# A change to a kernel

A Trainium2 kernel in Tile. Each change is traced through the code before it is run; then its result is given, and at the end why.

## The inputs

From the reference program:

~~~python
D_MODEL = 1024
BATCH = 1
SEQ = 1024
DEPTH = 1
EPS = 1e-6
SSM_WIDTH = 512
SSM_GROUP = 16
SSM_GROUPS = SSM_WIDTH // SSM_GROUP
SSM_STATE = 64
DT_MIN = 1e-3
DT_MAX = 1e-1
NSA_HEADS = 8
NSA_KV_HEADS = 2
GQA_RATIO = NSA_HEADS // NSA_KV_HEADS
HEAD_DIM = 64
NSA_WIDTH = NSA_HEADS * HEAD_DIM
KV_WIDTH = NSA_KV_HEADS * HEAD_DIM
CMP_LEN = 32
CMP_STRIDE = 16
CMP_HIDDEN = 256
SLC_LEN = 64
N_SEL = 16
N_LOCAL = 2
WINDOW = 512
Q_BLOCK = 128
BIG = 1e4
REL_BUCKETS = 32
REL_MAX_DIST = 128
D_FF = -(-8 * D_MODEL // (3 * 256)) * 256
IN_SIZES = [SSM_WIDTH, NSA_WIDTH] + [KV_WIDTH] * 6 + [3 * NSA_HEADS, 2 * D_MODEL]
IN_COLS = sum(IN_SIZES)
IN_SPLITS = [int(v) for v in np.cumsum(IN_SIZES)[:-1]]
kernel_name = "hybrid_s5_nsa_gated_block"
~~~

The reference program's inputs, by name, type and shape:

~~~text
x: float32 [1, 1024, 1024]
norm_mix_g: float32 [1, 1024]
w_in: float32 [1, 1024, 3864]
ssm_a_re: float32 [1, 32, 64]
ssm_a_im: float32 [1, 32, 64]
ssm_log_dt: float32 [1, 32]
ssm_b_re: float32 [1, 32, 64, 16]
ssm_b_im: float32 [1, 32, 64, 16]
ssm_c_re: float32 [1, 32, 16, 64]
ssm_c_im: float32 [1, 32, 16, 64]
ssm_d: float32 [1, 512]
ssm_w_glu: float32 [1, 512, 512]
w_up_ssm: float32 [1, 512, 1024]
cmp_pos_k: float32 [1, 32, 64]
cmp_pos_v: float32 [1, 32, 64]
cmp_w1_k: float32 [1, 2048, 256]
cmp_w2_k: float32 [1, 256, 64]
cmp_w1_v: float32 [1, 2048, 256]
cmp_w2_v: float32 [1, 256, 64]
rel_bias: float32 [32, 8]
w_up_nsa: float32 [1, 512, 1024]
w_out: float32 [1, 1024, 1024]
norm_ffn_g: float32 [1, 1024]
w_ffn_gate: float32 [1, 1024, 2816]
w_ffn_up: float32 [1, 1024, 2816]
w_ffn_down: float32 [1, 2816, 1024]
norm_final_g: float32 [1024]
~~~

## The kernel

This version passes the check below. Parts that the changes do not touch are left out, as marked.

~~~python
import math
import numpy as np
import concourse.bass as bass
import concourse.tile as tile
from concourse import mybir
F32 = mybir.dt.float32
FR = mybir.dt.float32r
I32 = mybir.dt.int32
AF = mybir.ActivationFunctionType
OP = mybir.AluOpType
PSUM = bass.MemoryType.PSUM
DRAM = bass.MemoryType.DRAM
P = 128
D = 1024
S = 1024
KD = D // P
FF = 2816
NF = FF // P
# ... lines 19 to 21 left out
GB = G // NB
Q0, KC0, VC0, KS0, VS0, KW0, VW0, GN0, GA0 = 512, 1024, 1152, 1280, 1408, 1536, 1664, 1792, 1816
NCMP = 63
# ... lines 25 to 31 left out
NPOW = 9
def run(gen, n=None):
    while n is None or n > 0:
        if next(gen, "end") == "end":
            return False
        n = None if n is None else n - 1
    return True
def beside(main, side, rate=1.0):
    debt, alive = 0.0, True
    for _ in main:
        debt += rate
        while alive and debt >= 1:
            debt -= 1
            alive = next(side, "end") != "end"
class Nothing:
# ... lines 47 to 49 left out
        return self
    def __getitem__(self, i):
        return self
    def __setitem__(self, i, v):
        pass
class Weights:
    SIZE = 1024
    def __init__(self, K, order):
# ... lines 58 to 67 stand in the diff
            K.nc.sync.dma_start(t, src)
# ... lines 69 to 75 stand in the diff
            lo = self.hl.tile([P, nk, nc_], FR, name="wl", tag="wl")
# ... lines 77 to 82 stand in the diff
        self.split(self.nu + s)
        self.load(self.nu + n)
    def next(self, name, r0, nk, c0, nc_, eng=("pool", "dve")):
        u = (name, r0, nk, c0, nc_, eng)
        if self.order is None:
            self.seen.append(u)
            return Nothing(), Nothing()
        assert self.order[self.nu] == u, (self.nu, u)
        self.split(self.nu + 2)
# ... lines 92 to 97 stand in the diff
        self.dry = order is None
        self.order = order
    def pool(self, name, bufs=1, side="left", space=None):
        if space is None:
            return self.tc.alloc_tile_pool(name=name, bufs=bufs, side=side)
        return self.tc.alloc_tile_pool(name=name, bufs=bufs, space=space)
    def ap(self, t, off, dims):
        return t if self.dry else bass.AP(tensor=t.tensor, offset=t.offset + off, ap=dims)
    def bank(self, tag):
        if self.ps is None:
            return self.tps.tile([P, 512], F32, name="T", tag="T")
        return self.ps.tile([P, 512], F32, name=tag, tag=tag, bufs={"a": 4, "b": 2, "c": 2}[tag])
    def mm3(self, ps, w, x, nk, wc, xc, wk=0, xk=0, start=True, stop=True):
        mm = self.nc.tensor.matmul
        for k in range(nk):
            yield
            a, b = w[0][:, wk + k, wc], w[1][:, wk + k, wc]
            c, d = x[0][:, xk + k, xc], x[1][:, xk + k, xc]
            mm(ps, a, c, start=start and k == 0, stop=False, skip_group_check=True)
            mm(ps, a, d, start=False, stop=False, skip_group_check=True)
            mm(ps, b, c, start=False, stop=stop and k == nk - 1, skip_group_check=True)
    def split(self, hi, lo, src, hi_eng="pool", lo_eng="dve"):
        nc = self.nc
        if hi_eng == "pool":
            nc.gpsimd.tensor_scalar(hi, src, 1.0, 1.0, op0=OP.mult, op1=OP.mult)
        elif hi_eng == "act":
            nc.scalar.copy(hi, src)
        else:
            nc.vector.tensor_copy(hi, src)
        (nc.gpsimd if lo_eng == "pool" else nc.vector).tensor_tensor(lo, src, hi, op=OP.subtract)
    def broadcast_row(self, pool, name, src):
        t = pool.tile([P, D], F32, name=name)
        self.nc.sync.dma_start(t, self.ap(src, 0, [[0, P], [1, D]]))
        self.nc.gpsimd.tensor_scalar(t, t, -0.5, 1.0, op0=OP.mult, op1=OP.mult)
        return t
    def rstd(self, pool, ss):
        nc, n = self.nc, ss.shape[1] if not self.dry else 1
        t = pool.tile([P, 4, n], F32, name="rstd", tag=f"rstd{n}", bufs=4)
        v, r, a, y = (t[:, i, :] for i in range(4))
        nc.scalar.activation(a, ss, AF.Sqrt, scale=1.0 / D, bias=self.eps)
        nc.vector.tensor_scalar(v, ss, 1.0 / D, EPS, op0=OP.mult, op1=OP.add)
        nc.vector.reciprocal(r, a)
        if n == 1:
            nc.vector.scalar_tensor_tensor(a, r, v, r, op0=OP.mult, op1=OP.mult)
        else:
            nc.vector.tensor_tensor(a, r, r, op=OP.mult)
            nc.vector.tensor_tensor(a, a, v, op=OP.mult)
        nc.vector.scalar_tensor_tensor(y, a, 3.0, r, op0=OP.subtract, op1=OP.mult)
        return y
    def norm(self, pool, x, g, name, eng, bufs=2, between=None):
        nc = self.nc
        ss = pool.tile([P, 1], F32, name="ss", tag="ss", bufs=4)
        xn = pool.tile([P, D], F32, name=name, tag=name, bufs=bufs)
        nc.scalar.activation(xn, x, AF.Square, accum_out=ss)
        if between:
            between()
        self.scaled(xn, x, self.rstd(pool, ss), g, eng)
        return xn
    def scaled(self, o, x, r, g, eng):
        nc = self.nc
        if eng == "dve":
            nc.vector.scalar_tensor_tensor(o, x, r, g, op0=OP.mult, op1=OP.mult)
        else:
            nc.gpsimd.tensor_scalar(o, x, r, 1.0, op0=OP.mult, op1=OP.mult)
            nc.gpsimd.tensor_tensor(o, o, g, op=OP.mult)
    def transposed(self, tags, xs, hi, lo, tt):
        nc = self.nc
        for h in range(2):
            ps = self.bank(tags[h])
            for k in range(4):
                nc.tensor.transpose(ps[:, k * P:k * P + P], xs[:, (4 * h + k) * P:(4 * h + k + 1) * P],
                                    self.ident)
            v = ps.rearrange("p (k t) -> p k t", k=4)
            o = slice(4 * h, 4 * h + 4), slice(tt * P, tt * P + P)
            nc.scalar.copy(hi[:, o[0], o[1]], v)
            nc.vector.tensor_tensor(lo[:, o[0], o[1]], v, hi[:, o[0], o[1]], op=OP.subtract)
    def constants(self):
        nc, A = self.nc, self.A
# ... lines 176 to 181 left out
        self.ident = t[:, 0:128]
# ... lines 183 to 190 left out
        self.gates = p.tile([P, 8, 24], F32, name="gates")
    def more_constants(self):
        self.nc.sync.dma_start(self.cst[:, 128:], self.A["consts"][:, 128:874])
    def head(self):
        nc, A = self.nc, self.A
        pool = self.pool("xin")
        xs, xt = {}, {}
        def load(tt):
            xt[tt] = pool.tile([P, D], F32, name="xt", tag="xt", bufs=6)
            nc.sync.dma_start(xt[tt], A["x"][tt * P:(tt + 1) * P, :])
        one = pool.tile([P, 1], F32, name="one")
# ... lines 202 to 208 left out
        wr = pool.tile([P, KD, 280], F32, name="vwr")
        src = A["w_in"].rearrange("(k p) c -> p k c", p=P)
        for at, c0, n in ((0, VS0, 128), (128, VW0, 128), (256, GN0, 24)):
# ... lines 212 to 234 left out
        wh, wl = (pool.tile([P, KD, 280], FR, name=n) for n in ("vwh", "vwl"))
        def norm(tt):
            between = (lambda: nc.scalar.activation(g[:, 512:D], b, AF.Copy, scale=-0.5)) if tt == 0 else None
            xs[tt] = self.norm(pool, xt.pop(tt), g, "xn", "dve", 3, between)
# ... lines 239 to 243 left out
        def v(tt):
            tok = slice(tt * P, tt * P + P)
            t = self.bank("a")
            for k in range(KD):
                a, b = self.h[0][:, k, tok], self.h[1][:, k, tok]
                o = t[:, 0:280]
                nc.tensor.matmul(o, a, wh[:, k, :], start=k == 0, stop=False)
                nc.tensor.matmul(o, a, wl[:, k, :], start=False, stop=False)
                nc.tensor.matmul(o, b, wh[:, k, :], start=False, stop=k == KD - 1)
            e = pool.tile([P, 4, 2, 64], FR, name="vev", tag="vev", bufs=2)
            f = t[:, 0:256].rearrange("p (a d) -> p a d", d=64)
            nc.scalar.copy(e[:, :, 0, :], f)
            nc.vector.tensor_tensor(e[:, :, 1, :], f, e[:, :, 0, :], op=OP.subtract)
            nc.vector.tensor_copy(self.gates[:, tt, :], t[:, 256:280])
            nc.sync.dma_start(self.vd[tt * P:tt * P + P, :],
                              e.rearrange("p a h d -> p (a h d)").bitcast(F32))
        for tt in range(8):
# ... lines 261 to 272 left out
        gf = self.gates.rearrange("p t c -> p (t c)")
# ... lines 274 to 314 left out
        nc, A = self.nc, self.A
# ... lines 316 to 341 left out
        nc, V, GP, AC = self.nc, self.nc.vector, self.nc.gpsimd, self.nc.scalar
# ... lines 343 to 372 left out
        are, aim = q[:, 0:32], q[:, 32:64]
# ... lines 374 to 376 left out
        V.tensor_tensor(ar, are, dt, op=OP.mult)
        V.tensor_tensor(th, aim, dt, op=OP.mult)
        yield
        k = x("k", P, 32)
        V.tensor_scalar(k, th, INV2PI, MAGIC, op0=OP.mult, op1=OP.add)
        V.tensor_scalar(k, k, MAGIC, None, op0=OP.subtract)
# ... lines 383 to 388 left out
        V.tensor_scalar(rr, th, INV2PI, None, op0=OP.mult)
# ... lines 390 to 393 left out
        V.tensor_scalar(self.rl, rhr, INV2PI, None, op0=OP.mult)
# ... lines 395 to 397 left out
        bc = lambda a: a[:, :, None].to_broadcast([P, 32, n])
        e = x("e", P, 32, n)
        V.tensor_tensor(e, mv, bc(ar), op=OP.mult)
# ... lines 401 to 407 left out
        V.tensor_scalar(th2, ar, 0.5, None, op0=OP.mult)
        AC.activation(th2, th2, AF.Tanh)
        turn, ta, tb = x("turn", P, 32, n), x("ta", P, 32, n), x("tb", P, 32, n)
# ... lines 411 to 413 left out
        AC.activation(sn, turn, AF.Sin, scale=TWO_PI)
        AC.activation(turn, turn, AF.Abs)
        AC.activation(cs, turn, AF.Sin, scale=-TWO_PI, bias=self.halfpi)
        sh = x("sh", P, 32)
        AC.activation(sh, th, AF.Sin, scale=0.5)
        self.pr, self.pi = t("pr", P, 32, n), t("pi", P, 32, n)
        V.tensor_tensor(self.pr, mag, cs, op=OP.mult)
        V.tensor_tensor(self.pi, mag, sn, op=OP.mult)
# ... lines 422 to 425 left out
        V.tensor_tensor(em, th2, u1, op=OP.mult)
        V.tensor_tensor(em, em, cs[:, :, 1], op=OP.mult)
        V.scalar_tensor_tensor(sh, sh, -2.0, sh, op0=OP.mult, op1=OP.mult)
        V.tensor_tensor(em, em, sh, op=OP.add)
        im = self.pi[:, :, 1]
        den, u2 = x("den", P, 32), x("u2", P, 32)
        V.tensor_tensor(den, are, are, op=OP.mult)
        V.tensor_tensor(u2, aim, aim, op=OP.mult)
        V.tensor_tensor(den, den, u2, op=OP.add)
# ... lines 435 to 437 left out
        V.tensor_tensor(u1, em, are, op=OP.mult)
        V.tensor_tensor(u2, im, aim, op=OP.mult)
        V.tensor_tensor(u1, u1, u2, op=OP.add)
        V.tensor_tensor(kr, u1, den, op=OP.mult)
        V.tensor_tensor(u1, im, are, op=OP.mult)
        V.tensor_tensor(u2, em, aim, op=OP.mult)
        V.tensor_tensor(u1, u1, u2, op=OP.subtract)
        V.tensor_tensor(ki, u1, den, op=OP.mult)
        krs, kis = x("krs", P, 32), x("kis", P, 32)
        V.tensor_scalar(krs, kr, self.sgn, None, op0=OP.mult)
        V.tensor_scalar(kis, ki, self.sgn, None, op0=OP.mult)
# ... lines 449 to 452 left out
        V.tensor_tensor(self.Bp, bst, b3(kr), op=OP.mult)
        GP.tensor_tensor(w, bsw, b3(kis), op=OP.mult)
        V.tensor_tensor(self.Bp, self.Bp, w, op=OP.add)
        w = x("w2", P, 32, 16)
        V.tensor_tensor(self.Bq, bsw, b3(krs), op=OP.mult)
        GP.tensor_tensor(w, bst, b3(ki), op=OP.mult)
        V.tensor_tensor(self.Bq, self.Bq, w, op=OP.subtract)
# ... lines 460 to 477 left out
        nc, V = self.nc, self.nc.vector
# ... lines 479 to 482 left out
        V.tensor_scalar(k, k, 127.0, None, op0=OP.min)
        hi = 0.693145751953125
# ... lines 485 to 489 left out
        V.scalar_tensor_tensor(d, r, 1.0, d, op0=OP.add, op1=OP.mult)
        V.tensor_scalar(i, k, 127.0, 2.0 ** 23, op0=OP.add, op1=OP.mult)
        V.tensor_tensor(out, d, i.bitcast(F32), op=OP.mult)
    def turns(self, eng, x, a, b, m, rh, rl):
        eng.tensor_tensor(a, m, rh, op=OP.mult)
        eng.tensor_tensor(b, m, rl, op=OP.mult)
        eng.tensor_tensor(x, a, b, op=OP.add)
        eng.tensor_scalar(x, x, MAGIC, MAGIC, op0=OP.add, op1=OP.subtract)
        eng.tensor_tensor(a, a, x, op=OP.subtract)
        eng.tensor_tensor(x, a, b, op=OP.add)
        eng.tensor_scalar(x, x, 0.5, -0.5, op0=OP.min, op1=OP.max)
    def s5(self):
        nc, V, GP, AC, T = self.nc, self.nc.vector, self.nc.gpsimd, self.nc.scalar, self.nc.tensor
# ... lines 503 to 508 left out
        pa, pb, kz = t("pa", P, GB, P + 1), t("pb", P, GB, P + 1), t("kz", 16, GB, 15, 16)
# ... lines 510 to 625 left out
        nc, A, V, T = self.nc, self.A, self.nc.vector, self.nc.tensor
# ... lines 627 to 638 left out
        src = [A["cmp_w1_" + kind].rearrange("(e l d) h -> e d l h", e=2, l=16) for kind in "kv"]
# ... lines 640 to 644 left out
        ws = [w1(0), w1(1)]
        for _ in range(6):
# ... lines 647 to 698 left out
        nc, V = self.nc, self.nc.vector
# ... lines 700 to 716 left out
                    sg = pool.tile([P, 512], F32, name="sg", tag="sg", bufs=2)
# ... lines 718 to 722 left out
        parts = [(slice(P * m, P * m + P), slice(512 * h, 512 * h + 512)) for m in range(8) for h in range(2)]
        sgs = []
        def load():
            sg = ev.tile([P, S], F32, name="sga", tag="sga", bufs=3)
            nc.sync.dma_start(sg, self.gd[0][P * len(sgs):P * len(sgs) + P])
            sgs.append(sg)
        for _ in range(2):
# ... lines 730 to 745 left out
    def attention_loads(self, kv, bp, qp):
        nc, V, GP = self.nc, self.nc.vector, self.nc.gpsimd
        dma = nc.sync.dma_start
        self.B = bp.tile([P, 4, 1024], F32, name="B")
# ... lines 750 to 763 left out
        raw = {}
# ... lines 765 to 773 left out
        def load_k(g):
            KS, KW = (kv.tile([P, S], FR, name=n, tag=n, bufs=2) for n in ("KS", "KW"))
# ... lines 776 to 809 left out
    def attention(self, pools, loads, up):
        nc, V, AC, GP, T = self.nc, self.nc.vector, self.nc.scalar, self.nc.gpsimd, self.nc.tensor
# ... lines 812 to 817 left out
        st, PT, O, sums, Ts = {}, {}, {}, {}, {}
        Q = self.Q
        def scores(n):
            g, i, pr, kind, r = units[n]
            KS, KW, KC = self.keys[g]
            big = i >= 4
            s = sps.tile([P, 1024 if big else 512], F32, name="S", tag=f"S{big}")
            def chunk(K, o, k0, w):
                for h in range(2):
                    T.matmul(s[:, o:o + w], Q[g, i][h][:, r, :], K[:, k0:k0 + w], start=h == 0, stop=h == 1,
                             skip_group_check=True)
            K, nk = (KW, P * min(i + 1, 5)) if kind else (KS, P * (i + 1))
# ... lines 830 to 843 left out
            if kind:
                if oc == 512:
                    sc, oc = tps.tile([P, 512], F32, name="T", tag="T"), 0
                w = 64 if oc == 384 else 256
                for h in range(2):
                    T.matmul(sc[:, oc:oc + w], Q[g, i][h][:, r, :], KC[:, 0:w], start=h == 0, stop=h == 1,
                             skip_group_check=True)
            st[n] = (s, o, nk, sc, oc)
        def biased(n):
# ... lines 853 to 856 left out
            at = 640 if big else 512
            p = pp.tile([P, 1024 if big else 640], F32, name="P", tag=f"P{big}", bufs=4)
# ... lines 859 to 865 left out
            if n % 2 == 0:
                sums[n // 2] = small.tile([P, 4], F32, name="sum", tag="sum", bufs=4)
            st[n] = (m, p, nk, at)
        def softmax(n):
            g, i, pr, kind, r = units[n]
            m, p, nk, at = st[n]
# ... lines 872 to 874 left out
            pc = p[:, at:at + NCMP]
            if kind:
                AC.activation(pc, pc, AF.Exp, bias=m[:, 1:2], scale=-1.0, accum_out=sm(1))
                if i == 0:
                    V.scalar_tensor_tensor(pc, pc, 1.0, self.m_cmp0, op0=OP.mult, op1=OP.mult,
                                           accum_out=sm(1))
        def scale(n):
# ... lines 882 to 886 left out
            for j in range(2):
                g, i, pr, _, r = units[n + j]
                m, p, nk, at = st[n + j]
                c, q = j * (1 + kind), (4 * g + r) * 3
                gate = lambda x: self.gates[:, i, q + x:q + x + 1]
# ... lines 892 to 895 left out
        def transpose(n):
            g, i, pr, kind, r = units[n]
            m, p, nk, at = st.pop(n)
# ... lines 899 to 905 left out
            hi, lo = PT[key]
            parts = []
# ... lines 908 to 912 left out
        def turn(n, j):
            p, cc, oh, ol = Ts[n][j]
            t = tps.tile([P, 4, P], F32, name="T", tag="T")
            for x, c in enumerate(cc):
                T.transpose(t[:, x, :], p[:, c:c + P], self.ident)
            AC.copy(oh, t[:, 0:len(cc), :])
            V.tensor_tensor(ol, t[:, 0:len(cc), :], oh, op=OP.subtract)
        def values(key):
            g, i, pr, kind = key
            hi, lo = PT.pop(key)
# ... lines 923 to 930 left out
            for c, v in chunks:
                for x in (hi, lo):
                    T.matmul(o, v, x[:, c].rearrange("p r q -> p (r q)"),
                             start=pr == 0 and kind == 0 and c == 0 and x is hi, stop=False,
                             skip_group_check=True)
        def result(g, i):
            f = small.tile([P, 2, 256], FR, name="of", tag="of", bufs=2)
            AC.copy(f, O[g, i])
            O[g, i] = O[g, i], f
        def output(g, i):
            o, f = O.pop((g, i))
            for e in range(2):
                T.matmul(o[:, e, :], self.J[:, e, :], f[:, e, :], start=False, stop=e == 1,
                         skip_group_check=True)
# ... lines 945 to 953 left out
        def start(n):
# ... lines 955 to 970 left out
            if n == 1:
                run(up, 1)
            biased(n)
        left = [(8, 0, 2), (49, 2, 3), (65, 5, 3)]
        def collect(n):
            while left and n >= left[0][0]:
                load_v(1, *left.pop(0)[1:])
# ... lines 978 to 981 left out
        for n, t in enumerate(place):
# ... lines 983 to 986 left out
                later(t + self.SCALE, scale, n - 1)
            later(t + self.TILES, transpose, n)
            parts = (min(i + 1, 5) + 4) // 4 if kind else (i + 4) // 4
            for j in range(parts):
                later(t + self.TURN[j], turn, n, j)
            if n % 4 >= 2:
                later(t + self.VALUES, collect, n)
                if pr and kind:
# ... lines 995 to 1001 stand in the diff
            for h in range(2):
                self.split(o[h][0][:, k], o[h][1][:, k], self.oT[k // 2][:, k % 2, 512 * h:512 * h + 512],
                           ("pool", "act")[(k + h) % 2], "dve")
        parts = [(m, h) for m in range(8) for h in range(2)]
        ld = []
        def load():
            m, h = parts[len(ld)]
            rows, t = slice(P * m, P * m + P), slice(512 * h, 512 * h + 512)
            sg, pa = (pool.tile([P, 512], F32, name=n, tag=n, bufs=5) for n in ("sgb", "pab"))
            nc.sync.dma_start(sg, self.gd[1, rows, t])
            nc.sync.dma_start(pa, self.pad[rows, t])
            ld.append((sg, pa))
        def merged(ps, m, h):
            t = slice(512 * h, 512 * h + 512)
            sg, pa = ld[2 * m + h]
            V.tensor_tensor(sg, ps, sg, op=OP.mult)
            V.tensor_tensor(sg, sg, pa, op=OP.add)
            self.split(m_[0][:, m, t], m_[1][:, m, t], sg, "dve", "pool")
            if len(ld) < 16:
# ... lines 1021 to 1027 stand in the diff
            for kk in range(0, 4, 2) if n == 0 else (None,):
                for i, h, b in ps:
                    c = slice(P * i, P * i + P)
                    if kk is None:
                        run(self.mm3(b, w, o[h], 4, c, slice(0, 512)))
                    else:
# ... lines 1034 to 1220 stand in the diff
        nc = self.nc
        self.dp = self.pool("dp", space=DRAM)
        self.qd = self.dram("qd", 2, 512, S)
        self.kd = self.dram("kd", 2, 2, P, S)
        self.vd = self.dram("vd", S, 512)
        self.cd = self.dram("cd", 2, P, S)
        self.gd = self.dram("gd", 2, D, S)
        self.zd = self.dram("zd", 4, P, 8, P)
        self.ud = self.dram("ud", 512, 8, P)
        self.kcd = self.dram("kcd", 2, 64, 126)
        self.vcd = self.dram("vcd", 2, NCMP, P)
        self.bd = self.dram("bd", 8, P, 384)
        self.pad = self.dram("pad", D, S)
        self.cpool = self.pool("consts")
        self.W = W = Weights(self, self.order)
        hp = self.pool("hp", side="right")
        self.h = [hp.tile([P, KD, S], FR, name=n) for n in ("hhi", "hlo")]
        self.ps = self.pool("ps", space=PSUM)
# ... lines 1239 to 1241 left out
        ev = self.pool("ev", 2, side="right")
        self.s5p = self.pool("s5p", side="right")
        up = self.pool("up", side="right")
        self.ut = up.tile([P, G, P], F32, name="ut")
# ... lines 1246 to 1251 left out
        W.ahead(2, 4)
        def along(side, rate):
            debt = 0.0
            while run(side, 1):
                debt += rate
                while debt >= 1:
# ... lines 1258 to 1268 left out
        def rest():
            yield from self.compress(gp)
            yield from self.glu(gp)
        side = rest()
        beside(proj, side, 0.459)
        run(side)
        gp.release()
        ev.release()
        hp.release()
        oTp = self.pool("oTp", side="right")
        self.oT = [oTp.tile([P, 2, S], F32, name=f"oT{g}") for g in range(2)]
        kv, bp, qp = (self.pool(n, b, side="right") for n, b in (("kv", 1), ("bp", 1), ("qp", 4)))
        ev = self.pool("aev", 6)
        loads = load_q, load_k, load_v, load_vc, load_bias, make_bias = self.attention_loads(kv, bp, qp)
        up = self.up_a(ev)
        run(up, 1)
# ... lines 1285 to 1288 left out
        run(up, 6)
        run(up, 4)
        make_bias(0)
        run(up, 2)
        self.ps.release()
        pp, small = (self.pool(n, b, side="right") for n, b in (("pp", 4), ("small", 1)))
        sps, tps, ops = (self.pool(n, b, space=PSUM) for n, b in (("sps", 1), ("tps", 3), ("ops", 2)))
        self.ptp, self.ps, self.tps = None, None, tps
        def ready():
            if self.ptp is None:
                run(up)
                ev.release()
                ap.release()
                self.ptp = self.pool("ptp", 1)
            return self.ptp
        self.attention((pp, ready, small, sps, tps, ops), loads, up)
        for p in (ops, tps, sps, self.ptp, small, pp, qp, bp, kv):
            p.release()
# ... lines 1307 to 1327 stand in the diff
        self.dp.release()
def _bucket(n):
    n = np.maximum(n, 0)
    nf = np.maximum(n, 1).astype(np.float32)
    large = 16 + (np.log(nf / np.float32(16)) / np.float32(math.log(8)) * np.float32(16)).astype(np.int32)
    return np.where(n < 16, n, np.minimum(large, 31))
def _constants():
    f = np.float32
# ... lines 1336 to 1352 left out
_NAMES = ["x", "norm_mix_g", "w_in", "ssm_a_re", "ssm_a_im", "ssm_log_dt", "ssm_b_re", "ssm_b_im",
          "ssm_c_re", "ssm_c_im", "ssm_d", "ssm_w_glu", "w_up_ssm", "cmp_pos_k", "cmp_pos_v",
          "cmp_w1_k", "cmp_w2_k", "cmp_w1_v", "cmp_w2_v", "rel_bias", "w_up_nsa", "w_out",
          "norm_ffn_g", "w_ffn_gate", "w_ffn_up", "w_ffn_down", "norm_final_g"]
# ... lines 1357 to 1362 left out
        arrays[n] = np.ascontiguousarray(a)
    arrays["consts"] = _constants()
    return arrays
def weight_order(A):
    n = Nothing()
    k = Kernel(n, n, A, n, None)
    k.program()
    return k.W.seen
# ... lines 1371 to 1377 stand in the diff
    out = nc.dram_tensor("out_0", (S, D), F32, kind="ExternalOutput").ap()
    order = weight_order(A)
    with tile.TileContext(nc) as tc, tc.manual_schedule():
        Kernel(nc, tc, A, out, order).program()
    r = run_bass_kernel_spmd(nc, [{f"in_{n}": a for n, a in arrays.items()}], core_ids=[0])
    return r.results[0]["out_0"][None]
~~~

## The check

Each version is built for the chip and then run in the instruction-level simulator with its race detector on. The run must end, and the outputs must be finite and agree with the reference within bounds. A version can fail by a data race, a semaphore race, a deadlock, NaN or inf, wrong values, a read of memory that it has not written, or a refusal by the build. The simulator fills memory that was never written with NaN and refuses most reads of bytes that still belong to an earlier tile. Tile gives a tile its slot at its first write; tiles of one tag take their slots in the order in which the code first writes them, while other ready work may be reordered; a deadlock over slots is found when the kernel is built.

## Change 1, to the kernel above

~~~diff
--- before.py
+++ after.py
@@ -58,10 +58,11 @@
         self.K, self.order, self.seen = K, order, []
         self.nl = self.ns = self.nu = 0
         self.loaded, self.done = {}, {}
+        self.limit = None
         self.raw, self.hl = K.pool("wraw", 2), K.pool("whl", 3)
     def load(self, n):
         K = self.K
-        while self.nl < min(n, len(self.order)):
+        while self.nl < self.upto(n):
             name, r0, nk, c0, nc_, _ = self.order[self.nl]
             t = self.raw.tile([P, nk, nc_], F32, name="wr", tag="wr")
             src = K.A[name][r0:r0 + P * nk, c0:c0 + nc_].rearrange("(k p) c -> p k c", p=P)
@@ -69,7 +70,7 @@
             self.loaded[self.nl] = t
             self.nl += 1
     def split(self, n):
-        while self.ns < min(n, len(self.order)):
+        while self.ns < self.upto(n):
             self.load(self.ns + 1)
             _, _, nk, _, nc_, eng = self.order[self.ns]
             hi = self.hl.tile([P, nk, nc_], FR, name="wh", tag="wh")
@@ -77,6 +78,11 @@
             self.K.split(hi, lo, self.loaded.pop(self.ns), *eng)
             self.done[self.ns] = hi, lo
             self.ns += 1
+    def upto(self, n):
+        return min(n, len(self.order) if self.limit is None else self.limit)
+    def until(self, name):
+        if self.order is not None:
+            self.limit = None if name is None else [u[0] for u in self.order].index(name)
     def ahead(self, s, n):
         if self.order is None:
             return
@@ -92,6 +98,146 @@
         self.load(self.nu + 4)
         self.nu += 1
         return self.done.pop(self.nu - 1)
+class Winograd:
+    def __init__(self, K, raw, pool, m, td, sd):
+        self.K, self.raw, self.pool, self.sd, self.late = K, raw, pool, sd, None
+        f = lambda j, h: [x[:, 4 * j:4 * j + 4, 512 * h:512 * h + 512] for x in m]
+        self.B = {1: f(0, 0), 2: f(1, 0), 3: f(1, 1), 4: td[2], 5: f(0, 1), 6: td[0], 7: td[1]}
+        self.mats = [(name, j) for j in range(NF // 2) for name in ("w_ffn_gate", "w_ffn_up")]
+        self.r, self.s, self.w, self.x, self.p = {}, {}, {}, {}, {}
+        self.gates = {}
+    def load(self, n):
+        if n >= len(self.mats):
+            return
+        K, (name, j) = self.K, self.mats[n]
+        ts = []
+        for kh in range(2):
+            t = (K.W.raw if n % 2 else self.raw).tile([P, 4, 256], F32, name="wr", tag="wr")
+            K.nc.sync.dma_start(t, K.A[name][512 * kh:512 * kh + 512, 256 * j:256 * j + 256]
+                                .rearrange("(k p) c -> p k c", p=P))
+            ts.append(t)
+        self.r[n] = lambda i, k: ts[k - 1][:, :, P * (i - 1):P * i]
+    def pair(self, n, a, b, src):
+        W, sh = self.K.W, [P, 2, 4, P]
+        hi, lo = W.hl.tile(sh, FR, name="wh", tag="wh"), W.hl.tile(sh, FR, name="wl", tag="wl")
+        if src is not None and b is not None:
+            self.K.split(hi, lo, src, "act", "dve")
+        else:
+            A = self.r[n]
+            for x, t in enumerate(((1, 1), (1, 2)) if b is not None else ((2, 2),)):
+                self.K.split(hi[:, x], lo[:, x], A(*t), "act", "dve")
+        self.w[n, a] = hi[:, 0], lo[:, 0]
+        if b is not None:
+            self.w[n, b] = hi[:, 1], lo[:, 1]
+    def t1(self, n):
+        if n < len(self.mats):
+            self.pair(n, 1, 2, None)
+    def sums(self, n):
+        if n >= len(self.mats):
+            return
+        GP, A = self.K.nc.gpsimd, self.r[n]
+        s = self.s[n] = self.pool.tile([P, 4, 4, P], F32, name="S", tag="S", bufs=1)
+        o = lambda i: s[:, i]
+        GP.tensor_tensor(o(1), A(2, 1), A(2, 2), op=OP.add)
+        GP.tensor_tensor(o(0), o(1), A(1, 1), op=OP.subtract)
+        GP.tensor_tensor(o(2), A(1, 1), A(2, 1), op=OP.subtract)
+        GP.tensor_tensor(o(3), A(1, 2), o(0), op=OP.subtract)
+    def t2(self, n):
+        if n < len(self.mats):
+            self.pair(n, 6, 5, self.s[n][:, 0:2])
+    def t3(self, n):
+        if n < len(self.mats):
+            self.pair(n, 7, 3, self.s.pop(n)[:, 2:4])
+    def t4(self, n):
+        if n < len(self.mats):
+            self.pair(n, 4, None, None)
+            self.r.pop(n)
+    def product(self, n, i, ps, first=True):
+        (wh, wl), (bh, bl) = self.w.pop((n, i)), self.B[i]
+        mm = self.K.nc.tensor.matmul
+        for k in range(4):
+            mm(ps, wh[:, k], bh[:, k], start=first and k == 0, stop=False, skip_group_check=True)
+            mm(ps, wh[:, k], bl[:, k], start=False, stop=False, skip_group_check=True)
+            mm(ps, wl[:, k], bh[:, k], start=False, stop=k == 3, skip_group_check=True)
+    def tile(self, name, bufs=3):
+        pool = self.pool if name in ("p1", "x11") else self.late
+        return pool.tile([P, 512], F32, name=name, tag=name, bufs=bufs)
+    def p1(self, n):
+        K = self.K
+        x = self.x[n] = K.bank("a")
+        self.product(n, 1, x)
+        p = self.p[n] = self.tile("p1")
+        K.nc.scalar.copy(p, x)
+    def out(self, n, i, h, t):
+        K, (name, j) = self.K, self.mats[n]
+        if name == "w_ffn_gate":
+            K.nc.scalar.activation(t, t, AF.Silu)
+            self.gates[j, i, h] = t
+        else:
+            K.nc.gpsimd.tensor_tensor(t, t, self.gates.pop((j, i, h)), op=OP.mult)
+            K.nc.sync.dma_start(self.sd[2 * j + i][h], t)
+    def p2(self, n):
+        K, (name, j) = self.K, self.mats[n]
+        x = self.x.pop(n)
+        self.product(n, 2, x, first=False)
+        t = self.tile("x11")
+        if name == "w_ffn_gate":
+            K.nc.scalar.activation(t, x, AF.Silu)
+            self.gates[j, 0, 0] = t
+        else:
+            K.nc.vector.tensor_tensor(t, x, self.gates.pop((j, 0, 0)), op=OP.mult)
+            K.nc.sync.dma_start(self.sd[2 * j][0], t)
+    def early(self):
+        self.sums(0)
+        self.p1(0)
+        self.p1(1)
+        self.p2(0)
+        self.p2(1)
+    def rest(self, n, early):
+        K, last = self.K, n + 1 == len(self.mats)
+        V, AC, GP = K.nc.vector, K.nc.scalar, K.nc.gpsimd
+        y = K.bank("b")
+        self.product(n, 6, y)
+        u2 = self.p.pop(n)
+        V.tensor_tensor(u2, u2, y, op=OP.add)
+        if not early:
+            self.p2(n)
+            self.t4(n)
+            self.load(n + 2)
+        z = K.bank("a")
+        self.product(n, 5, z)
+        p5 = self.tile("p5")
+        AC.copy(p5, z)
+        if n:
+            self.t1(n + 1)
+        v = K.bank("b")
+        self.product(n, 7, v)
+        u3 = self.tile("u3")
+        V.tensor_tensor(u3, u2, v, op=OP.add)
+        GP.tensor_tensor(p5, u3, p5, op=OP.add)
+        self.out(n, 1, 1, p5)
+        self.product(n, 3, z, first=False)
+        V.tensor_tensor(u2, u2, z, op=OP.add)
+        self.out(n, 0, 1, u2)
+        if last:
+            self.after()
+        self.t2(n + 1)
+        c = K.bank("c")
+        self.product(n, 4, c)
+        V.tensor_tensor(u3, u3, c, op=OP.add)
+        self.out(n, 1, 0, u3)
+    def run(self, after):
+        self.after = after
+        self.t2(0)
+        for n in range(len(self.mats)):
+            self.t3(n)
+            self.sums(n + 1)
+            if n < 2:
+                self.t4(n)
+                self.load(n + 2)
+            else:
+                self.p1(n)
+            self.rest(n, n < 2)
 class Kernel:
     def __init__(self, nc, tc, A, out, order):
         self.nc, self.tc, self.A, self.out = nc, tc, A, out
@@ -995,7 +1141,7 @@
                     later(t + self.VALUES + self.OUTPUT, output, g, i)
         for t, _, f, a in sorted(steps, key=lambda e: e[:2]):
             f(*a)
-    def up_b(self, pool, m_, x1):
+    def up_b(self, pool, m_):
         nc, V = self.nc, self.nc.vector
         o = [[pool.tile([P, 4, 512], FR, name=f"o{n}{h}") for n in "hl"] for h in range(2)]
         for k in range(4):
@@ -1021,7 +1167,6 @@
                 load()
         for _ in range(5):
             load()
-        self.load_x1(x1)
         for n in range(4):
             w = self.W.next("w_up_nsa", 0, 4, 256 * n, 256, ("act", "dve"))
             ps = [(i, h, self.bank("a")) for i in range(2) for h in range(2)]
@@ -1034,187 +1179,166 @@
                         run(self.mm3(b, w, o[h], 2, c, slice(0, 512), kk, kk, kk == 0, kk == 2))
                     if kk != 0:
                         merged(b, 2 * n + i, h)
-    def load_x1(self, x1):
-        for t in range(4):
-            self.nc.scalar.dma_start(
-                x1[t], self.A["x"][256 * t:256 * t + 256, :].rearrange("(t p) d -> p t d", p=P))
-    def merge(self, pool, m, x1):
-        nc, V, mm = self.nc, self.nc.vector, self.nc.tensor.matmul
+    def merge(self, pool, m, td, xd, ffn):
+        nc, V, AC, GP, mm = self.nc, self.nc.vector, self.nc.scalar, self.nc.gpsimd, self.nc.tensor.matmul
         g = self.broadcast_row(pool, "gffn", self.A["norm_ffn_g"])
-        xns = {}
-        ssq = [pool.tile([P, 2, 4], F32, name=f"ssq{i}") for i in range(4)]
-        scr = pool.tile([P, 256], F32, name="scr")
-        def part(w, kh, tt, banks):
+        x1, xns = {}, {}
+        def load(tt):
+            x1[tt] = pool.tile([P, D], F32, name="x1", tag="x1", bufs=4)
+            nc.scalar.dma_start(x1[tt], self.A["x"][P * tt:P * tt + P, :])
+        def part(w, u, tt, o):
             t = slice(P * tt, P * tt + P)
-            o = banks[tt // 2][:, 256 * (tt % 2):256 * (tt % 2) + 256]
-            for k in range(4):
-                a, b = m[0][:, 4 * kh + k, t], m[1][:, 4 * kh + k, t]
-                st = kh == 0 and k == 0 and tt % 2 == 0
-                mm(o, a, w[0][:, k, :], start=st, stop=False, skip_group_check=True)
-                mm(o, a, w[1][:, k, :], start=False, stop=False, skip_group_check=True)
-                mm(o, b, w[0][:, k, :], start=False, stop=False, skip_group_check=True)
-        def add(tp, q, banks):
-            c = slice(256 * q, 256 * q + 256)
-            o = x1[tp][:, :, c]
-            V.tensor_tensor(o, o, banks[tp].rearrange("p (t c) -> p t c", t=2), op=OP.add)
-            for u in range(2):
-                nc.scalar.activation(scr, x1[tp][:, u, c], AF.Square, accum_out=ssq[tp][:, u, q:q + 1])
-        def norm(tp):
-            ss = pool.tile([P, 2], F32, name="ss2", tag="ss2", bufs=4)
-            V.tensor_reduce(ss, ssq[tp], axis=mybir.AxisListType.X, op=OP.add)
-            r = self.rstd(pool, ss)
-            for u in range(2):
-                xn = xns[2 * tp + u] = pool.tile([P, D], F32, name="xn", tag="xn", bufs=3)
-                self.scaled(xn, x1[tp][:, u, :], r[:, u:u + 1], g, "pool" if u else "dve")
+            for k in range(2):
+                a, b = m[0][:, 2 * u + k, t], m[1][:, 2 * u + k, t]
+                mm(o, a, w[0][:, k, :], start=u == 0 and k == 0, stop=False)
+                mm(o, a, w[1][:, k, :], start=False, stop=False)
+                mm(o, b, w[0][:, k, :], start=False, stop=u == 3 and k == 1)
+        def add(tt, q, o):
+            x = x1[tt][:, 512 * q:512 * q + 512]
+            V.tensor_tensor(x, x, o, op=OP.add)
+        def norm(tt):
+            xns[tt] = self.norm(pool, x1[tt], g, "xn", "dve", 2)
+            nc.scalar.dma_start(xd[tt], x1.pop(tt))
         def turn(tt):
-            self.transposed("bc", xns.pop(tt), m[0], m[1], tt)
-        for q in range(3):
-            banks = None
-            for kh in range(2):
-                w = self.W.next("w_out", 512 * kh, 4, 256 * q, 256, ("act", "dve"))
-                banks = banks or [self.bank("a") for _ in range(4)]
-                for tt in range(8):
-                    part(w, kh, tt, banks)
-                    if kh and tt % 2:
-                        add(tt // 2, q, banks)
-        ws = [self.W.next("w_out", 512 * kh, 4, 768, 256, ("pool", "pool")) for kh in range(2)]
-        banks = [self.bank("a") for _ in range(4)]
-        for tt in (0, 1, 2, 3):
-            part(ws[0], 0, tt, banks)
-        for tt in (0, 1, 2, 3):
-            part(ws[1], 1, tt, banks)
-            if tt % 2:
-                add(tt // 2, 3, banks)
-                norm(tt // 2)
-        for tt in (4, 5, 6, 7):
-            part(ws[0], 0, tt, banks)
-        turn(0)
-        self.W.ahead(2, 3)
-        for tt in (4, 5):
-            part(ws[1], 1, tt, banks)
-        add(2, 3, banks)
-        turn(1)
-        for tt in (6, 7):
-            part(ws[1], 1, tt, banks)
-        add(3, 3, banks)
-        turn(2)
-        norm(2)
-        turn(3)
-        norm(3)
-        for tt in (4, 5, 6, 7):
-            yield
-            turn(tt)
-    def ffn(self, pool, sp, h, x1, before):
-        nc, V, AC, W = self.nc, self.nc.vector, self.nc.scalar, self.W
+            if tt < 4:
+                self.transposed("bc", xns.pop(tt), m[0], m[1], tt)
+                return
+            xs, ps = xns.pop(tt), [self.bank(t) for t in "bc"]
+            for h in range(2):
+                for k in range(4):
+                    nc.tensor.transpose(ps[h][:, k * P:k * P + P], xs[:, (4 * h + k) * P:(4 * h + k + 1) * P],
+                                        self.ident)
+            pb, pc = (p.rearrange("p (k t) -> p k t", k=4) for p in ps)
+            at, c = slice(P * tt, P * tt + P), slice(P * (tt - 4), P * (tt - 4) + P)
+            first = lambda i, j: m[i][:, 4 * j:4 * j + 4, c].bitcast(F32)
+            v = lambda n: pool.tile([P, 4, P], F32, name=n, tag=n, bufs=1)
+            t1, t2, t3, t4, b22 = (v(n) for n in ("t1", "t2", "t3", "t4", "b22"))
+            V.tensor_tensor(t1, pb, first(0, 0), op=OP.subtract)
+            AC.copy(b22, pc)
+            GP.tensor_tensor(t1, t1, first(1, 0), op=OP.subtract)
+            V.tensor_tensor(t3, b22, pb, op=OP.subtract)
+            GP.tensor_tensor(t2, b22, t1, op=OP.subtract)
+            GP.tensor_tensor(t4, first(0, 1), t2, op=OP.subtract)
+            GP.tensor_tensor(t4, t4, first(1, 1), op=OP.add)
+            for x, hi, lo in ((b22, m[0][:, 4:8, at], m[1][:, 4:8, at]),
+                              (t3, td[1][0][:, :, c], td[1][1][:, :, c]),
+                              (t1, m[0][:, 0:4, at], m[1][:, 0:4, at]),
+                              (t2, td[0][0][:, :, c], td[0][1][:, :, c]),
+                              (t4, td[2][0][:, :, c], td[2][1][:, :, c])):
+                self.split(hi, lo, x, "act", "dve")
+        unit = lambda u, q: self.W.next("w_out", 256 * u, 2, 512 * q, 512, ("act", "dve"))
+        for tt in range(4):
+            load(tt)
+        for q in range(2):
+            banks = [self.bank("a") for _ in range(4)]
+            for u in range(4):
+                w = unit(u, q)
+                for tt in range(4):
+                    part(w, u, tt, banks[tt])
+                    if u == 3:
+                        add(tt, q, banks[tt])
+                        if q and tt < 2:
+                            norm(tt)
+        load(4)
+        load(5)
+        for first in (4, 6):
+            for q in range(2):
+                banks = [self.bank("a") for _ in range(2)]
+                for u in range(4):
+                    w = unit(u, q)
+                    last = first == 6 and q == 1
+                    if last and u >= 2:
+                        if u == 2:
+                            ffn.load(1)
+                        ffn.t1(u - 2)
+                    for i in range(2):
+                        tt = first + i
+                        part(w, u, tt, banks[i])
+                        if u == 3:
+                            add(tt, q, banks[i])
+                            if q:
+                                norm(tt)
+                    if first == 4 and q == 0:
+                        turn(u)
+                        if u < 2:
+                            norm(u + 2)
+                            load(u + 6)
+                    if first == 6 and q == 0 and u % 2:
+                        turn(4 + u // 2)
+                    if first == 6 and q == 0 and u == 0:
+                        ffn.load(0)
+        ffn.early()
+        turn(6)
+        turn(7)
+    def down_loads(self, pool, sd):
+        order, raw, parts = [(h, f) for h in range(2) for f in range(NF)], [], []
+        def load(n):
+            while len(raw) < min(n, len(order)):
+                h, f = order[len(raw)]
+                t = pool.tile([P, 512], F32, name="sr", tag="sr", bufs=4)
+                self.nc.sync.dma_start(t, sd[f][h])
+                raw.append(t)
+        def split(n):
+            load(n)
+            while len(parts) < min(n, len(order)):
+                hi, lo = (pool.tile([P, 512], FR, name=x, tag=x, bufs=3) for x in ("shi", "slo"))
+                self.split(hi, lo, raw[len(parts)], "act", "dve")
+                parts.append((hi, lo))
+        return order, parts, load, split
+    def down(self, pool, loads, xd):
+        nc, V, AC, mm = self.nc, self.nc.vector, self.nc.scalar, self.nc.tensor.matmul
         gf = self.broadcast_row(pool, "gfin", self.A["norm_final_g"])
-        s = {}
-        def gate_up(f):
-            hi = sp.tile([P, S], FR, name="shi", tag="shi")
-            lo = sp.tile([P, S], FR, name="slo", tag="slo")
-            s[f] = hi, lo
-            sg = {}
-            def products(w, i, q=None, ps=None):
-                ps = ps or self.bank("a")
-                c = slice(0, 512) if q is None else slice(256 * (q % 2), 256 * (q % 2) + 256)
-                t = slice(512 * i + c.start, 512 * i + c.stop)
-                run(self.mm3(ps[:, c], w, h, KD, slice(0, P), t, start=c.start == 0))
-                return ps
-            def gated(ps, i):
-                sg[i] = pool.tile([P, 512], F32, name="sg", tag="sg", bufs=3)
-                AC.activation(sg[i], ps, AF.Silu)
-            def finished(ps, i):
-                t = slice(512 * i, 512 * i + 512)
-                V.tensor_tensor(sg[i], ps, sg[i], op=OP.mult)
-                self.split(hi[:, t], lo[:, t], sg[i], "act", "dve")
-            def gate(w, i):
-                gated(products(w, i), i)
-            def up(w, i):
-                finished(products(w, i), i)
-            nxt = lambda n: W.next(n, 0, KD, P * f, P, ("act", "dve"))
-            wg = nxt("w_ffn_gate")
+        order, parts, load, split = loads
+        x1 = {}
+        def square(x, ss):
+            scr = pool.tile([P, D], F32, name="scr", tag="scr", bufs=1)
+            AC.activation(scr[:, 0:512] if x.shape[1] == 512 else scr, x, AF.Square, accum_out=ss)
+        def scaled(tt, c, r, eng):
+            x = x1[tt][:, c]
+            self.scaled(x, x, r, gf[:, c], eng)
+            nc.sync.dma_start(self.out[P * tt:P * tt + P, c], x)
+        def added(tt, banks, ss):
+            for c in range(2):
+                x = x1[tt][:, 512 * c:512 * c + 512]
+                V.tensor_tensor(x, x, banks[c], op=OP.add)
+                if ss is not None:
+                    square(x, ss[:, c:c + 1])
+        for n, (h, f) in enumerate(order):
             if f == 0:
-                wu = nxt("w_ffn_up")
-                for i in range(2):
-                    g = products(wg, i, 2 * i)
-                    u = products(wu, i, 2 * i)
-                    run(before, 1)
-                    if i:
-                        run(before)
-                    products(wg, i, 2 * i + 1, g)
-                    gated(g, i)
-                    if i == 0:
-                        run(before, 1)
-                    products(wu, i, 2 * i + 1, u)
-                    finished(u, i)
-                    if i == 0:
-                        run(before, 1)
-                return
-            gate(wg, 0)
-            gate(wg, 1)
-            wu = nxt("w_ffn_up")
-            up(wu, 0)
-            W.ahead(2, 4)
-            up(wu, 1)
-        def down(c, last):
-            ws = [W.next("w_ffn_down", P * (2 * c + f), 1, 0, D, ("act", "dve")) for f in range(2)]
-            ss = [s.pop(2 * c + f) for f in range(2)]
-            sums = {}
-            def tiles(tts):
-                parts = [(tt, ch, self.bank("bc"[ch])) for tt in tts for ch in range(2)]
-                for f in range(2):
-                    (hi, lo), (wh, wl) = ss[f], ws[f]
-                    for tt, ch, ps in parts:
-                        t, col = slice(P * tt, P * tt + P), slice(512 * ch, 512 * ch + 512)
-                        nc.tensor.matmul(ps, hi[:, t], wh[:, 0, col], start=f == 0, stop=False)
-                        nc.tensor.matmul(ps, hi[:, t], wl[:, 0, col], start=False, stop=False)
-                        nc.tensor.matmul(ps, lo[:, t], wh[:, 0, col], start=False, stop=f == 1)
-                        if f:
-                            x = x1[tt // 2][:, tt % 2, col]
-                            V.tensor_tensor(x, x, ps, op=OP.add)
-                            if tt >= 6 and last:
-                                square(x, sums[tt][:, ch:ch + 1])
-            def square(x, ss):
-                scr = pool.tile([P, D], F32, name="scr", tag="scr", bufs=1)
-                AC.activation(scr[:, 0:512] if x.shape[1] == 512 else scr, x, AF.Square, accum_out=ss)
-            def scaled(tt, c, r, eng):
-                x = x1[tt // 2][:, tt % 2, c]
-                self.scaled(x, x, r, gf[:, c], eng)
-                nc.sync.dma_start(self.out[P * tt:P * tt + P, c], x)
-            def pair(tp):
-                r = self.rstd(pool, sums[tp])
-                for u in range(2):
-                    scaled(2 * tp + u, slice(0, D), r[:, u:u + 1], ("dve", "pool")[u])
-            if not last:
-                for tp in range(4):
-                    tiles((2 * tp, 2 * tp + 1))
-                return
-            for i in range(4):
-                sums[i] = pool.tile([P, 2], F32, name=f"ssf{i}")
-            end = pool.tile([P, 2, 2], F32, name="ssf67")
-            sums[6], sums[7] = end[:, 0], end[:, 1]
-            for tp in range(3):
-                if tp:
-                    pair(tp - 1)
-                tiles((2 * tp, 2 * tp + 1))
-                for u in range(2):
-                    square(x1[tp][:, u, :], sums[tp][:, u:u + 1])
-            tiles((6,))
-            pair(2)
-            tiles((7,))
-            V.tensor_reduce(sums[3], end, axis=mybir.AxisListType.X, op=OP.add)
-            r = self.rstd(pool, sums[3])
-            scaled(6, slice(0, D), r[:, 0:1], "dve")
-            scaled(7, slice(512, D), r[:, 1:2], "pool")
-            scaled(7, slice(0, 512), r[:, 1:2], "dve")
-        n = NF // 2
-        for c in range(n):
-            gate_up(2 * c)
-            if c and c < n - 1:
-                down(c - 1, False)
-            gate_up(2 * c + 1)
-            if c == n - 1:
-                down(c - 1, False)
-        down(n - 1, True)
+                banks = [[self.bank("a" if tt < 2 else "bc"[c]) for c in range(2)] for tt in range(4)]
+            split(n + 2)
+            load(n + 4)
+            hi, lo = parts[n]
+            wh, wl = self.W.next("w_ffn_down", P * f, 1, 0, D, ("act", "dve"))
+            if f == 16:
+                for tt in range(4 * h, 4 * h + 4):
+                    x1[tt] = pool.tile([P, D], F32, name="x1f", tag="x1f", bufs=8)
+                    nc.sync.dma_start(x1[tt], xd[tt])
+            for tt in range(4):
+                t = slice(P * tt, P * tt + P)
+                for c in range(2):
+                    ps, col = banks[tt][c], slice(512 * c, 512 * c + 512)
+                    mm(ps, hi[:, t], wh[:, 0, col], start=f == 0, stop=False)
+                    mm(ps, hi[:, t], wl[:, 0, col], start=False, stop=False)
+                    mm(ps, lo[:, t], wh[:, 0, col], start=False, stop=f == NF - 1)
+                if f < NF - 1:
+                    continue
+                if h == 0:
+                    added(tt, banks[tt], None)
+                    continue
+                ss, one = (pool.tile([P, k], F32, name=f"ssf{k}", tag=f"ssf{k}", bufs=4) for k in (2, 1))
+                added(4 + tt, banks[tt], ss)
+                V.tensor_reduce(one, ss, axis=mybir.AxisListType.X, op=OP.add)
+                r = self.rstd(pool, one)
+                if tt < 3:
+                    scaled(4 + tt, slice(0, D), r, "pool" if tt == 1 else "dve")
+                else:
+                    scaled(7, slice(512, D), r, "pool")
+                    scaled(7, slice(0, 512), r, "dve")
+            if h and 2 <= f < 10 and f % 2 == 0:
+                one = pool.tile([P, 1], F32, name="ssf1", tag="ssf1", bufs=4)
+                square(x1[f // 2 - 1], one)
+                scaled(f // 2 - 1, slice(0, D), self.rstd(pool, one), "dve")
     def dram(self, name, *sh):
         return self.dp.tile(list(sh), F32, name=name)
     def program(self):
@@ -1307,21 +1431,33 @@
         self.ps = self.pool("ps2", space=PSUM)
         mp = self.pool("mp")
         m = [mp.tile([P, KD, S], FR, name=n) for n in ("mhi", "mlo")]
-        x1 = [mp.tile([P, 2, D], F32, name=f"x1{i}") for i in range(4)]
         pool = self.pool("ubp", side="right")
-        self.up_b(pool, m, x1)
+        self.up_b(pool, m)
         pool.release()
         oTp.release()
+        tp, rp, fp = self.pool("tp"), self.pool("rp", 2), self.pool("fp")
+        td = [[tp.tile([P, 4, 512], FR, name=f"T{i}{n}") for n in "hl"] for i in range(3)]
+        sd = [[self.dram(f"sd{f}{h}", P, 512) for h in range(2)] for f in range(NF)]
+        xd = [self.dram(f"xd{t}", P, D) for t in range(8)]
+        W.until("w_ffn_down")
+        ffn = Winograd(self, rp, fp, m, td, sd)
         pool = self.pool("mgp", side="right")
-        fp, sp = self.pool("fp"), self.pool("sp", 4)
-        merge = self.merge(pool, m, x1)
-        run(merge, 1)
-        self.ffn(fp, sp, m, x1, merge)
+        self.merge(pool, m, td, xd, ffn)
         pool.release()
-        sp.release()
-        fp.release()
-        mp.release()
-        self.ps.release()
+        ds = self.pool("ds", side="right")
+        ffn.late = self.pool("fl", side="right")
+        loads = self.down_loads(ds, sd)
+        def after():
+            W.until(None)
+            W.ahead(2, 4)
+            loads[3](1)
+        ffn.run(after)
+        for p in (ffn.late, fp, rp, tp, mp):
+            p.release()
+        pool = self.pool("dn")
+        self.down(pool, loads, xd)
+        for p in (pool, ds, self.ps):
+            p.release()
         self.W.hl.release()
         self.W.raw.release()
         self.cpool.release()
@@ -1371,7 +1507,7 @@
 def kernel(**inputs):
     import concourse.bacc as bacc
     from concourse.bass_utils import run_bass_kernel_spmd
-    nc = bacc.Bacc("TRN2", target_bir_lowering=False, num_devices=1)
+    nc = bacc.Bacc("TRN2", target_bir_lowering=False, num_devices=1, dynamic_dma_scratch_size=1024)
     arrays = _arrays(inputs)
     A = {n: nc.dram_tensor(f"in_{n}", a.shape, mybir.dt.from_np(a.dtype), kind="ExternalInput").ap()
          for n, a in arrays.items()}
~~~

### Trace

1. Hunks in order.
- `Weights`: `limit`, `upto`, `until` cap prefetch (tags "wr" 2 slots, "wh"/"wl" 3 each).
- `Winograd`: new class. Raw loads alternate between pool `rp` and `W.raw`; it uses tag "S", tiles "p1", "x11", "p5", "u3", and PSUM tags a, b, c.
- `up_b`: loses `x1`; `load_x1` goes.
- `merge`: rewritten per token tile, writing `m`, `td`, `xd`.
- `ffn` is replaced by `down_loads` and `down`, reading `sd` and `xd` from DRAM.
- `program`: new pools tp, rp, ds, fl, dn.
- `Bacc`: scratch is set to 1024.

2. Weight limit. `until("w_ffn_down")` takes the index L of the first down unit. There are 24 `w_out` units before it: 8 in the first loop, 16 in the next. Gate and up no longer go through `next`, so the dry run does not record them. `next` at L-2 runs `split(nu + 2)`, capped at L, so both last units are split and no down unit is started early. `after` clears the limit while nu = L, so the later assertion in `next` matches.

3. hl slots, three per tag, in code order. At u=2 of the last pass L-2 and L-1 are live; `t1(0)` takes L-3's slot, whose products were already emitted. At u=3, `t1(1)` takes L-2's. `early` consumes both t1 tiles. Then `t2(0)` takes L-1's, and `t3(0)` and `t4(0)` take the t1 slots. In `rest(0)`, 6 and 5 empty t2(0), 7 and 3 empty t3(0), then `t2(1)` is written and 4 empties t4(0). For n=1, `t3(1)` and `t4(1)` fit beside t2(1); `t1(2)` follows product 5, `t2(2)` follows product 3.
 Middle trip n=2: t1(2), t2(2), t3(2) fill three slots; `t4(2)` comes after `p2(2)`, which used up t1(2). `t1(3)` follows product 5 and `t2(3)` follows product 3. At n=21 only t4(21) is live when `W.ahead(2, 4)` writes two down units. No request precedes the accesses that free its slot.

4. Raw slots. `load(0)` fills both rp slots. `load(1)` fills both `W.raw` slots after `next(L-2)` has split everything. `load(n + 2)` follows `t4(n)`, the last reader of r[n]; `sums(n)` and `t1(n)` came before. `sums(n+1)` needs r[n+1], loaded one trip earlier: r[2] by n=0, r[3] by n=1, r[4] in `rest(2)`. At n=21 `t4` has finished with `W.raw` before `after` reloads it. S has one slot: `sums(n+1)` follows `t3(n)`, its last reader.

5. Is the algebra right? S1=A21+A22 lies in o(1), S2=S1−A11 in o(0), S3=A11−A21 in o(2), S4=A12−S2 in o(3). `pair(n, 6, 5, ...)` thus gives 6→S2, 5→S1; `pair(n, 7, 3, ...)` gives 7→S3, 3→S4. In `turn`, t1=B12−B11 (hi and lo both subtracted), t3=B22−B12, t2=B22−t1, t4=B21−t2, the negative of the usual T4. They go to f(0,1), td[1], td[0], td[2], which `B` names 5, 7, 6, 4; B22 stays in f(1,1).
 u2=P1+P6, u3=u2+P7, C22=u3+P5, C12=u2+(P5+P3), C21=u3+P4 with the sign already turned, C11=P1+P2. All four blocks are correct, and `out` and `p2` put them in `sd[2j+i][h]` accordingly. Operands are re-split from fp32 sums, so cancellation costs little.

6. PSUM accumulation. `p1` copies x, then `p2` multiplies with `first=False` into the same bank. Per the Trainium skill's PSUM page, a matmul without the first flag adds where the written bit is set; product 1 set it over the whole [P,512] bank, and nothing else starts a group there in between. The same holds for z (5, copy, 3). A start only clears its own 2 KiB bank, so groups in other banks are untouched. Reads and writes of one bank by different engines are tile accesses and get waits.
 Counts: a holds x[0], x[1], then z; b holds y and v; c one. `down` takes four a, two b, two c: eight banks exactly, re-taken at h=1 after `added`.

7. `m` is input and output of `merge`. Does `turn` overwrite columns still needed? turn(0..3) run during first=4, q=0, when tiles 0-3 have both q done. turn(4), turn(5) run in first=6, q=0, after tiles 4 and 5. turn(6), turn(7) come after all parts. `first(i, j)` reads columns tt−4, written by turn(tt−4) earlier. `early` reads only tokens 0-511, complete by then.
 x1 has 4 slots: loads 4 and 5 follow norm(0), norm(1); loads 6 and 7 follow norm(2), norm(3). xn has 2: `turn(u)` precedes `norm(u + 2)`. norm(4) and norm(5) follow turn(2), turn(3); norm(6) and norm(7) follow turn(4), turn(5). Each is closed by code order.

8. p1, x11, p5, u3 have 3 slots. A gate tile from n=2j lives until n=2j+1's `out` (for x11, its `p2`); at most two are computing or held, with the third still draining its DMA. p1(2) comes after gate p1(0) was popped in `rest(1)`.

9. Operands. In `turn`, `V.tensor_tensor(t1, pb, first(0, 0))` and t3 have one PSUM input each; GpSimd touches only SBUF tiles (t1, t2, t4, S, p5, t). In `p2` the Vector multiply has one PSUM input. Matmul operands are float32r tiles written by copy or subtract. Four-dimensional pair splits have shape [P,2,4,P] on all sides.

10. Space, in bytes per partition, at the `merge` peak: wraw 8192, whl 24576, mp 65536, tp 49152, rp 8192, fp 8192+6144+6144=20480, mgp 4096+16384+8192+10240+256=39168. The sum is 215296. The Trainium skill's SBUF page gives 224 KiB active less the descriptor scratch; with 1024 scratch that is 228352, leaving 13056. Printed constants take 874×4 + 768 = 4264; some constant lines are left out. Was the scratch used? Every printed DMA goes out on sync or scalar, whose descriptors are not kept in SBUF. Afterwards ds 20480 + fl 12288 = 32768 replaces mgp.

11. Pool order: right side mgp, then ds, fl; left mp, tp, rp, fp, released fp, rp, tp, mp, then dn. Last-in-first-out holds on each side.

12. `down`. `loads[3](1)` reads sd[0][0], written by p2(1). parts keep n and n+1 live of 3; sr keeps n+2 and n+3 of 4. x1f loads at f=16 of each h read `xd`, written by norm. At h=1, f=2,4,6,8 finish tiles 0-3; f=21 finishes 4-7. `rstd` gets one column, and its −2 factor meets the −0.5 in `gf`. DRAM write-to-read orders go through DRAM tiles, which are tracked.

13. Weighing: no printed line yields a fault. The riskiest new access is the reuse of the three hl slots across t1 to t4, closed by `p2` preceding `self.t4(n)` in `rest`. Left-out constants bound the space only loosely, with about 8 KiB spare. The forecast is a pass.

Verdict before the run: it passes the check (chance of passing: 84 in 100).

### Result

The version passed the check. It also gave the right result on a Trainium2 chip.

## Why change 1 passed

A near version deadlocked:

~~~text
DeadlockException: Deadlock detected!
Tile x1_9030 (needed by I-9031, InstDMACopy from kernel.py::1188) is waiting for a slot of tag 'x1' (without tag= or offset=, a tile's tag is its name) of pool 'mgp' (bufs=4); all of that tag's slots are held by x1_8710, x1_8712, x1_8992, x1_8994.
Tile wr_9047 (needed by I-9048, InstDMACopy from kernel.py::69) is waiting for a slot of tag 'wr' (without tag= or offset=, a tile's tag is its name) of pool 'wraw' (bufs=2); all of that tag's slots are held by wr_8940, wr_9002.
If the tiles on a line above must be live at the same time, raise bufs= for their tag or give some of them another tag.
[cut]
~~~

From that version to this one (the hunks that bear on the fault; 3 others are left out):

~~~diff
--- before.py
+++ after.py
@@ -113,5 +113,5 @@
         ts = []
         for kh in range(2):
-            t = (self.raw if n % 2 else K.W.raw).tile([P, 4, 256], F32, name="wr", tag="wr")
+            t = (K.W.raw if n % 2 else self.raw).tile([P, 4, 256], F32, name="wr", tag="wr")
             K.nc.sync.dma_start(t, K.A[name][512 * kh:512 * kh + 512, 256 * j:256 * j + 256]
                                 .rearrange("(k p) c -> p k c", p=P))
@@ -1203,6 +1203,4 @@
             if tt < 4:
                 self.transposed("bc", xns.pop(tt), m[0], m[1], tt)
-                if tt < 2:
-                    load(tt + 6)
                 return
             xs, ps = xns.pop(tt), [self.bank(t) for t in "bc"]
@@ -1251,4 +1249,6 @@
                     last = first == 6 and q == 1
                     if last and u >= 2:
+                        if u == 2:
+                            ffn.load(1)
                         ffn.t1(u - 2)
                     for i in range(2):
@@ -1263,9 +1263,9 @@
                         if u < 2:
                             norm(u + 2)
+                            load(u + 6)
                     if first == 6 and q == 0 and u % 2:
                         turn(4 + u // 2)
                     if first == 6 and q == 0 and u == 0:
                         ffn.load(0)
-                        ffn.load(1)
         ffn.early()
         turn(6)
~~~

The fragile place is the four-slot tag `x1` in `merge`. After `load(4)` and `load(5)`, tiles 2, 3, 4 and 5 hold all four slots. The printed version runs `turn(u)`, then `norm(u + 2)`, then `load(u + 6)`, so tile 2's last accesses, the Square, the Vector read in `scaled` and the store to `xd`, are issued before tile 6 asks for a slot; the same goes for 3 and 7.

The near version called `load(tt + 6)` inside `turn`, ahead of `norm(u + 2)`. Its message fits: `x1_9030` waits while four `x1` tiles hold every slot (likely tiles 2 to 5). The load is an `nc.scalar.dma_start`, and the Square that leads to tile 2's release is issued later on that same scalar stream, so neither proceeds. The `wr` line is likely a consequence: the `w_out` splits also use "act" and stand behind the same DMA.

Another changed place is not named by this message. `ffn.load(0)` used to draw from `K.W.raw` while `w_out` units still needed those two slots. Now `load(0)` takes `rp`, and `load(1)` takes `K.W.raw` only at `u == 2` of the last pass, once the capped `split` has consumed every `w_out` raw tile. That earlier placement alone was not run. The rule that a tile must be released before its slot is rewritten comes from the message.

The trace in hindsight. The forecast was right. Step 7 decided it: "loads 6 and 7 follow norm(2), norm(3)" is the order the near version broke, though the step leaves out that the load and the Square share the scalar stream. Step 4 covers the second moved place, the raw slots. Step 13 ranks the three `hl` slots as riskiest, while the near run shows `x1` broke first. Recounted: 24 `w_out` units, 22 matrices, 215296 bytes and 13056 spare before constants all hold. Step 10 rested partly on left-out constant lines; the passing build settles that space doubt, and the pass on the chip covers the smaller scratch there.

To carry over. When a load into a full rotating tag is moved, check that the last access to the tile it replaces is issued earlier, above all when the load and that access are on the same engine's stream.
